# A change to a kernel

A Trainium2 kernel in Tile. Each change is traced through the code before it is run; then its result is given, and at the end why.

## The inputs

From the reference program:

~~~python
D_MODEL = 1024
BATCH = 1
SEQ = 1024
DEPTH = 2
N_A = DEPTH // 2
N_B = DEPTH - N_A
N_VRES = max(N_A - 1, 0)
HEAD_DIM = 64
N_HEADS = D_MODEL // HEAD_DIM
D_FF = 4 * D_MODEL
DECAY_LORA = 64
AAA_LORA = 64
MV_LORA = 32
GATE_LORA = 160
Q_BLOCK = 128
N_MOD = 6
NORM_EPS = 1e-6
GN_EPS = 64e-5
L2_EPS = 1e-12
kernel_name = 'yoco_rwkv7_fox_hybrid'
_drawn_inputs = setup_inputs
def setup_inputs(seed: int = 0) -> dict:
    key = jax.random.key(seed)
    keys = iter(jax.random.split(key, 48))
    f32 = jnp.float32
    def nrm(shape, scale):
        return jax.random.normal(next(keys), shape, f32) * scale
    def unif(shape, lo, hi):
        return jax.random.uniform(next(keys), shape, f32, lo, hi)
    D = D_MODEL
    return {
        'x': nrm((BATCH, SEQ, D), 1.0),
        'c': nrm((BATCH, D), 1.0),
        'mod_w': nrm((DEPTH, D, N_MOD * D), 0.2 * D ** -0.5),
        'mod_b': nrm((DEPTH, N_MOD * D), 0.01),
        'norm_mix_g': 1.0 + nrm((DEPTH, D), 0.02),
        'norm_mlp_g': 1.0 + nrm((DEPTH, D), 0.02),
        'mlp_up': nrm((DEPTH, D, D_FF), D ** -0.5),
        'mlp_down': nrm((DEPTH, D_FF, D), D_FF ** -0.5),
        'rw_mu': unif((N_A, 6, D), 0.0, 1.0),
        'rw_wr': nrm((N_A, D, D), D ** -0.5),
        'rw_wk': nrm((N_A, D, D), D ** -0.5),
        'rw_wv': nrm((N_A, D, D), D ** -0.5),
        'rw_wo': nrm((N_A, D, D), D ** -0.5),
        'rw_w0': unif((N_A, D), -6.0, 0.0),
        'rw_w1': nrm((N_A, D, DECAY_LORA), D ** -0.5),
        'rw_w2': nrm((N_A, DECAY_LORA, D), 0.1 * DECAY_LORA ** -0.5),
        'rw_a0': nrm((N_A, D), 0.1),
        'rw_a1': nrm((N_A, D, AAA_LORA), D ** -0.5),
        'rw_a2': nrm((N_A, AAA_LORA, D), 0.1 * AAA_LORA ** -0.5),
        'rw_g1': nrm((N_A, D, GATE_LORA), D ** -0.5),
        'rw_g2': nrm((N_A, GATE_LORA, D), GATE_LORA ** -0.5),
        'rw_kk': 0.85 + nrm((N_A, D), 0.02),
        'rw_ka': 1.0 + nrm((N_A, D), 0.02),
        'rw_rk': nrm((N_A, N_HEADS, HEAD_DIM), 0.1),
        'rw_lnw': 1.0 + nrm((N_A, D), 0.02),
        'rw_lnb': nrm((N_A, D), 0.01),
        'rw_v0': 1.0 + nrm((N_VRES, D), 0.02),
        'rw_v1': nrm((N_VRES, D, MV_LORA), D ** -0.5),
        'rw_v2': nrm((N_VRES, MV_LORA, D), 0.1 * MV_LORA ** -0.5),
        'kv_norm_g': 1.0 + nrm((D,), 0.02),
        'kv_mod_w': nrm((D, 2 * D), 0.2 * D ** -0.5),
        'kv_mod_b': nrm((2 * D,), 0.01),
        'kv_w': nrm((D, 2 * D + N_HEADS), D ** -0.5),
        'kv_fb': unif((N_HEADS,), 1.0, 5.0),
        'kv_kg': 1.0 + nrm((HEAD_DIM,), 0.02),
        'fx_wqg': nrm((N_B, D, 2 * D), D ** -0.5),
        'fx_qg': 1.0 + nrm((N_B, HEAD_DIM), 0.02),
        'fx_wo': nrm((N_B, D, D), D ** -0.5),
        'final_g': 1.0 + nrm((D,), 0.02),
    }
def setup_inputs(seed=0):
    import zlib
    import numpy as np
    out = dict(_drawn_inputs(seed))
    spreads = {}
    factors = {'norm_mix_g': 2.76,
     'rw_w1': 8.0,
     'rw_w2': 8.0,
     'rw_kk': 4.916,
     'rw_ka': 4.842,
     'rw_lnw': 5.403,
     'rw_lnb': 24.213,
     'kv_norm_g': 8.0,
     'kv_mod_b': 8.0,
     'kv_kg': 8.0,
     'fx_qg': 8.0,
     'final_g': 23.912,
     'norm_mlp_g': 3.259}
    for name, (base, spread) in spreads.items():
        noise = np.random.default_rng([zlib.crc32(name.encode()), seed]).standard_normal(out[name].shape)
        drawn = base * np.exp(spread * noise) if base else spread * noise
        out[name] = __import__('jax').numpy.asarray(drawn.astype(out[name].dtype))
    for name, factor in factors.items():
        out[name] = (out[name] * factor).astype(out[name].dtype)
    return out
~~~

## The kernel

This version passes the check below. Parts that the changes do not touch are left out, as marked.

~~~python
from contextlib import ExitStack
import concourse.bass as bass
import concourse.tile as tile
from concourse import mybir
F32 = mybir.dt.float32
F32R = mybir.dt.float32r
BF16 = mybir.dt.bfloat16
AF = mybir.ActivationFunctionType
ALU = mybir.AluOpType
AX = mybir.AxisListType
PSUM = bass.MemoryType.PSUM
T = 1024
HT = 512
D = 1024
KT = 8
NH = 16
HD = 64
FF = 4096
NCH = 16
EPS = 1e-6
GN_EPS = 64e-5
DECAY = 0.6065306597126334
_COLS = [("modb0", 48), ("modb1", 48), ("kvmodb", 16), ("nmix0", 8), ("nmix1", 8), ("nmlp0", 8), ("nmlp1", 8),
         ("mu", 48), ("a0", 8), ("kk", 8), ("ka", 8), ("rk", 8), ("lnw", 8), ("lnb", 8),
         ("kvg", 8), ("fing", 8), ("kg", 1), ("qg", 1), ("c", 8), ("fb", 1)]
PC = {}
# ... lines 27 to 30 left out
NPRM = _o
_CC = [("ident", 128), ("ones", 128), ("blk", 128), ("tri", 128), ("mask", 128),
       ("maskqk", 128), ("mask16", 64)]
CC = {}
# ... lines 35 to 38 left out
NCST = _o
# ... lines 40 to 44 left out
    def put(n, a):
        c[:, CC[n]:CC[n] + a.shape[1]] = a
# ... lines 47 to 55 left out
class K:
    def __init__(self, tc, ap, dbg=None):
        self.tc, self.nc, self.ap = tc, tc.nc, ap
        self.dbg = dbg or {}
    def tap(self, name, src):
        if name in self.dbg:
            self.nc.sync.dma_start(out=self.dbg[name], in_=src)
    def col(self, name, i=0, n=1):
        o = PC[name] + i
        return self.prm[:, o:o + n]
    def cst(self, name, w=None):
        o = CC[name]
        return self.cs[:, o:o + (w or dict(_CC)[name])]
    def t(self):
        return self.tp.tile([128, HT], F32, name="t", tag="t")
    def bank(self):
        p, tag, n = self.banks[self.nbank % len(self.banks)]
        self.nbank += 1
        return p.tile([128, HT], F32, name=tag, tag=tag, bufs=n)
    def small(self):
        p, tag, n = self.smalls[self.nsmall % len(self.smalls)]
        self.nsmall += 1
        return p.tile([128, HT], F32, name=tag, tag=tag, bufs=n)
    def load_w(self, src, shape=(128, KT, 128)):
        nc = self.nc
        raw = self.wp.tile(list(shape), F32, name="wraw", tag="wraw", bufs=self.NW[0])
        wh = self.wp.tile(list(shape), F32R, name="wh", tag="wh", bufs=self.NW[1])
        wl = self.wp.tile(list(shape), F32R, name="wl", tag="wl", bufs=self.NW[1])
        self.w_load = nc.sync.dma_start(out=raw, in_=src)
        nc.scalar.copy(out=wh, in_=raw)
        self.weng.tensor_tensor(out=wl, in0=raw, in1=wh.bitcast(F32), op=ALU.subtract)
        return wh, wl
    def mm3(self, ps, wh, wl, hs, k, first, last):
        mm = self.nc.tensor.matmul
        for p, (_, hh, hl) in zip(ps, hs):
            mm(out=p, lhsT=wh, rhs=hh[k], start=first, stop=False)
        for p, (_, hh, hl) in zip(ps, hs):
            mm(out=p, lhsT=wh, rhs=hl[k], start=False, stop=False)
        for p, (_, hh, hl) in zip(ps, hs):
            mm(out=p, lhsT=wl, rhs=hh[k], start=False, stop=last)
    def drain(self, g):
        for _ in g:
            pass
    def beside(self, g, other, n):
        due = 0.0
        while True:
            try:
                next(g)
            except StopIteration as e:
                return e.value
            due += n
            self.take(other, int(due))
            due -= int(due)
    def take(self, g, n):
        for _ in range(n):
            next(g, None)
    def proj(self, hs, src, mts, evac, lead=1):
        mts = list(mts)
        for g in [mts[:lead]] + [[m] for m in mts[lead:]]:
            w = [self.load_w(src(m)) for m in g]
            ps = [[self.bank() for _ in hs] for _ in g]
            for js in ([[j] for j in range(len(hs))] if len(g) > 1 else [range(len(hs))]):
                for k in range(KT):
                    for i in range(len(g)):
                        self.mm3([ps[i][j] for j in js], w[i][0][:, k], w[i][1][:, k], [hs[j] for j in js], k, k == 0, k == KT - 1)
                        yield
            for i, m in enumerate(g):
                for p, h in zip(ps[i], hs):
                    evac(m, h[0], p)
    def split(self, out_h, out_l, src, eng=None):
        self.nc.scalar.copy(out=out_h, in_=src)
        (eng or self.nc.vector).tensor_tensor(out=out_l, in0=src, in1=out_h.bitcast(F32), op=ALU.subtract)
    def mod(self, src, n0, bcol, out):
        nc = self.nc
        mp, bufs, n = self.mod_pool
        for c in range(0, D, n):
            acc = mp.tile([128, n], F32, name="modacc", tag="modacc", bufs=2 if bufs > 5 else 1)
            for k in range(KT):
                w = mp.tile([128, n], F32, name="modw", tag="modw", bufs=bufs)
                self.mod_load = nc.sync.dma_start(out=w, in_=src[k * 128:(k + 1) * 128, n0 + c:n0 + c + n])
                ck = self.cact[:, k:k + 1]
                if k == 0:
                    nc.vector.tensor_scalar(out=acc, in0=w, scalar1=ck, scalar2=None, op0=ALU.mult)
                else:
                    nc.vector.scalar_tensor_tensor(out=acc, in0=w, scalar=ck, in1=acc, op0=ALU.mult, op1=ALU.add)
                yield
            ps = self.small()
            for i in range(n // 128):
                nc.tensor.matmul(out=ps[:, i:i + 1], lhsT=acc[:, i * 128:(i + 1) * 128], rhs=self.cst("ones", 1), start=True, stop=True)
            i = c // 128
            nc.vector.tensor_tensor(out=out[:, i:i + n // 128], in0=ps[:, 0:n // 128], in1=self.prm[:, bcol + i:bcol + i + n // 128], op=ALU.add)
            yield
    def layer_mod(self, l, j):
        o = l * 48 + j * 8
        return self.mod(self.ap["modw"][l], j * D, PC[f"modb{l}"] + j * 8, self.md[:, o:o + 8])
    def mdc(self, l, j):
        return self.md[:, l * 48 + j * 8:l * 48 + j * 8 + 8]
    def gains(self, g, sc, out):
        self.nc.vector.scalar_tensor_tensor(out=out, in0=sc, scalar=1.0, in1=g, op0=ALU.add, op1=ALU.mult)
    def newton(self, ps, eps, out, tmp):
        nc = self.nc
        nc.vector.scalar_tensor_tensor(out=tmp, in0=out, scalar=-0.5, in1=out, op0=ALU.mult, op1=ALU.mult)
        nc.vector.scalar_tensor_tensor(out=tmp, in0=ps, scalar=eps, in1=tmp, op0=ALU.add, op1=ALU.mult)
        nc.vector.scalar_tensor_tensor(out=out, in0=tmp, scalar=1.5, in1=out, op0=ALU.add, op1=ALU.mult)
    def rms(self, x, out, groups=(3, 7)):
        self.drain(self.rms_g(x, out, groups))
    def rms_g(self, x, out, groups=(3, 7)):
        nc = self.nc
        ps = self.small()
# ... lines 165 to 177 left out
    def normed(self, x, rs, A, sh, hh, hl):
        nc = self.nc
        for k in range(KT):
            t = self.t()
            nc.vector.scalar_tensor_tensor(out=t, in0=x[k], scalar=A[:, k:k + 1], in1=rs, op0=ALU.mult, op1=ALU.mult)
            nc.scalar.activation(out=hh[k], in_=t, func=AF.Identity, bias=sh[:, k:k + 1])
            nc.vector.scalar_tensor_tensor(out=hl[k], in0=t, scalar=sh[:, k:k + 1], in1=hh[k].bitcast(F32), op0=ALU.add, op1=ALU.subtract)
    def pool(self, es, name, bufs=1, side="left", space=None):
        kw = dict(space=space) if space else {}
        return es.enter_context(self.tc.tile_pool(name=name, bufs=bufs, side=side, **kw))
    def run(self, stop=99):
        tc, nc, ap = self.tc, self.nc, self.ap
        V, S = nc.vector, nc.scalar
        with ExitStack() as es:
            cp = self.cp = self.pool(es, "const")
            self.prm = cp.tile([128, NPRM], F32, name="prm")
            nc.sync.dma_start(out=self.prm, in_=ap["prm"])
            self.cs = cp.tile([128, NCST], F32, name="cs")
            nc.sync.dma_start(out=self.cs, in_=ap["cst"])
            self.eps = cp.tile([128, 1], F32, name="eps")
            V.memset(self.eps, EPS)
            self.gneps = cp.tile([128, 1], F32, name="gneps")
            V.memset(self.gneps, GN_EPS)
            self.ones_d = cp.tile([128, 128], F32, name="ones_d")
            V.memset(self.ones_d, 1.0 / D)
            self.blk_m = cp.tile([128, 128], F32, name="blk_m")
            V.tensor_scalar(out=self.blk_m, in0=self.cst("blk"), scalar1=1.0 / HD, scalar2=None, op0=ALU.mult)
            self.identb = cp.tile([128, 128], BF16, name="identb")
            V.tensor_copy(out=self.identb, in_=self.cst("ident"))
            self.maskqk = cp.tile([128, 128], BF16, name="maskqk")
            V.tensor_copy(out=self.maskqk, in_=self.cst("maskqk"))
            self.cact = cp.tile([128, 8], F32, name="cact")
# ... lines 210 to 212 left out
            self.a0h = cp.tile([128, 8], F32, name="a0h")
            V.tensor_scalar(out=self.a0h, in0=self.col("a0", 0, 8), scalar1=0.5, scalar2=None, op0=ALU.mult)
            self.kah = cp.tile([128, 8], F32, name="kah")
            V.tensor_scalar(out=self.kah, in0=self.col("ka", 0, 8), scalar1=0.5, scalar2=None, op0=ALU.mult)
            self.ka1 = cp.tile([128, 8], F32, name="ka1")
            V.tensor_scalar(out=self.ka1, in0=self.col("ka", 0, 8), scalar1=-0.5, scalar2=1.0, op0=ALU.mult, op1=ALU.add)
            self.qg8 = cp.tile([128, 1], F32, name="qg8")
            V.tensor_scalar(out=self.qg8, in0=self.col("qg"), scalar1=-HD ** -0.5, scalar2=None, op0=ALU.mult)
            self.md = cp.tile([128, 112], F32, name="md")
            self.A = cp.tile([128, 40], F32, name="A")
            self.G = cp.tile([128, 32], F32, name="G")
            dr = es.enter_context(tc.tile_pool(name="dram", bufs=1, space=bass.MemoryType.DRAM))
            dt = lambda n, s, d=F32: dr.tile(s, d, name=n)
# ... lines 226 to 236 left out
            self.tp = self.pool(es, "tmp", 4)
            self.wp = self.pool(es, "wring", 3)
            self.weng = nc.gpsimd
            pg = self.pool(es, "pg", space=PSUM)
            self.banks, self.nbank = [(pg, "pj", 2)], 0
            self.smalls, self.nsmall = [(pg, "pms", 1)], 0
            er = es.enter_context(ExitStack())
            zp = self.pool(er, "zp")
            self.zt = zp.tile([128, T], F32, name="zt")
            self.sv = zp.tile([128, KT, HD], F32, name="sv")
            self.pe = self.pool(er, "pe", space=PSUM)
            el = es.enter_context(ExitStack())
            rest, done, dense = self.phase_rwkv(el)
            units = self.phase_wkv(er, rest, done)
            e1 = es.enter_context(ExitStack())
            ed = es.enter_context(ExitStack())
            eg = es.enter_context(ExitStack())
            x = [None, None]
            wo = lambda m: ap["wo"][m]
            def beside():
                yield from dense
                el.close()
                self.xq = self.pool(e1, "x0", side="right")
                self.hp = self.pool(ed, "hp", 8, side="right")
                self.mid = self.pool(eg, "mid", 3, side="right")
                while self.ngated < KT:
                    yield
                x[0] = self.load_x(self.xq, 0)
                hs = self.gated(0, self.hp)
                yield from self.proj([hs], wo, range(KT), self.residual(x, self.G[:, 0:8]), lead=2)
                yield from self.mlp(x, 0, (0,), self.hp, self.mid)
# ... lines 268 to 271 left out
            if stop <= 2:
                return
            ex = es.enter_context(ExitStack())
            px = self.pool(ex, "px", space=PSUM)
            self.banks = [(pg, "pj", 2)] * 2 + [(px, "pk", 4)] * 4
            self.smalls = [(pg, "pms", 1), (px, "pmt", 1)]
            x[1] = self.load_x(self.pool(es, "x1"), 1)
            e3 = es.enter_context(ExitStack())
            hp2 = self.pool(e3, "hp2", 8)
            eh = es.enter_context(ExitStack())
            hp1 = self.pool(eh, "hp1", 8)
            with ExitStack() as e2:
                self.mod_pool = self.pool(e2, "mp"), 2, D
                hs = self.gated(1, hp1)
                self.take(m0, self.ND[0])
                self.drain(self.proj([hs], wo, range(KT), self.residual(x, self.G[:, 0:8]), lead=2))
                m1 = self.mlp(x, 0, (1,), hp1, md)
                self.take(m1, 2)
                self.take(m0, self.ND[1])
                self.drain(m0)
                self.take(m1, 40)
                def mods():
                    for j in range(6):
                        yield from self.layer_mod(1, j)
                    for j in range(2):
                        yield from self.mod(ap["kvmodw"], j * D, PC["kvmodb"] + j * 8, self.md[:, 96 + j * 8:104 + j * 8])
                self.beside(mods(), m1, self.NMD)
                for o, j in ((16, 2), (24, 5)):
                    V.tensor_scalar(out=self.G[:, o:o + 8], in0=self.mdc(1, j), scalar1=1.0, scalar2=None, op0=ALU.add)
                self.gains(self.col("nmix1", 0, 8), self.mdc(1, 1), self.A[:, 16:24])
                self.gains(self.col("nmlp1", 0, 8), self.mdc(1, 4), self.A[:, 24:32])
                self.gains(self.col("kvg", 0, 8), self.md[:, 104:112], self.A[:, 32:40])
                self.take(m1, 100)
                rs = self.rs = [xq.tile([128, HT], F32, name=f"rs{j}") for j in range(2)]
                self.rms(x[0], rs[0])
# ... lines 307 to 316 left out
            def queries():
                yield from self.query(q0, ev)
                q1 = self.norm_half(x, 1, rs[1], self.A[:, 16:24], self.mdc(1, 0), hp)
                yield from self.query(q1, ev)
# ... lines 321 to 329 left out
    def norm_half(self, x, j, rs, A, sh, hp):
        hh = [hp.tile([128, HT], F32R, name="hh", tag="hh") for k in range(KT)]
        hl = [hp.tile([128, HT], F32R, name="hl", tag="hl") for k in range(KT)]
        self.normed(x[j], rs, A, sh, hh, hl)
        return j, hh, hl
    N0 = 17
    NR = 4
    NMD = 4.5
    SG = 2
    EF = 1
    NG8 = 0.8
    UA = 7
    UC = 10
    NMW = 5
    NMA = 7
    KL = 4
    RP = 0
    MK = 0
    KA = 16
    NS0 = 40
    NS = 1.5
    NA = 2.2
    NW = (2, 2)
    NB = 5.4
    NC = 3
    NP = (3, 3, 3)
    PR = 2.2
    NG = 2
    ND = (20, 40)
    GATE = True
    def tap_x(self, x, stop, at):
        if stop == at:
            for j in range(2):
                for k in range(KT):
                    self.nc.sync.dma_start(out=self.ap["out"][k][:, j * HT:(j + 1) * HT], in_=x[j][k])
        return stop == at
    def load_x(self, pool, j):
        x = [pool.tile([128, HT], F32, name=f"x{j}{k}") for k in range(KT)]
        for k in range(KT):
            self.nc.sync.dma_start(out=x[k], in_=self.ap["xT"][k][:, j * HT:(j + 1) * HT])
        return x
    def phase_rwkv(self, es):
        tc, nc, ap = self.tc, self.nc, self.ap
        V, S, G = nc.vector, nc.scalar, nc.gpsimd
# ... lines 374 to 376 left out
        al = hp1.tile([64, T], F32, name="al")
        def lw(ns, k):
            t = hp1.tile([128, 160], F32, name="lw", tag="lw", bufs=3)
            o = 0
            for n in ns:
                w = ap[n].shape[2]
                nc.sync.dma_start(out=t[:, o:o + w], in_=ap[n][:, k])
                o += w
            return t
        h = [None, [hp1.tile([128, HT + 1], F32, name=f"hb{k}") for k in range(KT)]]
        eh = ExitStack()
        hp0 = self.pool(eh, "h0", side="right")
        h[0] = [hp0.tile([128, HT + 1], F32, name=f"ha{k}") for k in range(KT)]
# ... lines 390 to 394 left out
        with ExitStack() as ex:
            xp = self.pool(ex, "xin")
            x = [self.load_x(xp, 0), None]
            rs = [xp.tile([128, HT], F32, name=f"rs{j}") for j in range(2)]
            def norm_g(j):
                for k in range(KT):
                    if j == 0:
                        G.memset(h[0][k][:, 0:1], 0.0)
                    else:
                        G.tensor_copy(out=h[1][k][:, 0:1], in_=h[0][k][:, HT:HT + 1])
                    t = self.t()
                    V.scalar_tensor_tensor(out=t, in0=x[j][k], scalar=self.A[:, k:k + 1], in1=rs[j], op0=ALU.mult, op1=ALU.mult)
                    S.activation(out=h[j][k][:, 1:], in_=t, func=AF.Identity, bias=self.mdc(0, 0)[:, k:k + 1])
                    yield
# ... lines 409 to 417 left out
            def second():
                x[1] = self.load_x(xp, 1)
                yield from self.rms_g(x[1], rs[1])
                yield from norm_g(1)
# ... lines 422 to 425 left out
            def mods():
                for i in (2, 3, 4, 5):
                    yield from self.layer_mod(0, i)
                V.tensor_scalar(out=self.G[:, 0:8], in0=self.mdc(0, 2), scalar1=1.0, scalar2=None, op0=ALU.add)
                V.tensor_scalar(out=self.G[:, 8:16], in0=self.mdc(0, 5), scalar1=1.0, scalar2=None, op0=ALU.add)
                self.gains(self.col("nmlp0", 0, 8), self.mdc(0, 4), self.A[:, 8:16])
# ... lines 432 to 446 left out
        def done():
            self.banks, self.smalls = banks, smalls
            self.take(v, self.N0)
            eh.close()
        def dense():
            yield from v
            yield from self.lora_wa(h, 1, lw, al)
            for i in (1, 2, 0):
                yield from self.stream(h, 1, i, xj, ev, al)
            yield from self.lora_g(h, 1, lw)
        def rest():
            for _ in self.both(self.lora_g(h, 0, lw), r, 3):
                self.take(m, 1)
                yield
            self.drain(m)
        return rest(), done, dense()
    def both(self, a, b, n):
        for _ in a:
            yield
            for _ in range(n):
                if next(b, 0) is None:
                    yield
        yield from b
    def lora_wa(self, h, j, lw, al):
        nc, S = self.nc, self.nc.scalar
        s = slice(j * HT, (j + 1) * HT)
        ps = self.bank()
        for k in range(KT):
            w = lw(("w1", "a1"), k)
            xx = self.shift(h[j][k])
            for i, o in ((1, 0), (4, 64)):
                nc.tensor.matmul(out=ps[o:o + 64], lhsT=w[:, o:o + 64], rhs=self.mix(h[j][k], xx, i, k), start=k == 0, stop=k == KT - 1)
                yield
        S.activation(out=self.zt[0:64, s], in_=ps[0:64], func=AF.Tanh)
        S.copy(out=al[:, s], in_=ps[64:128])
    def lora_g(self, h, j, lw):
        nc, S = self.nc, self.nc.scalar
        s = slice(j * HT, (j + 1) * HT)
        ps = [self.bank() for _ in range(2)]
# ... lines 486 to 496 left out
    def stream(self, h, half, which, xj, ev, al, lead=2):
        nc, ap = self.nc, self.ap
        V, S, PE = nc.vector, nc.scalar, nc.tensor
# ... lines 500 to 502 left out
        def e(n, b=2):
            return ev.tile([128, HT], F32, name=n, tag=n, bufs=b)
        def evac_v(m, j, ps):
# ... lines 506 to 512 left out
            mean = ev.tile([128, 8], F32, name="vm", tag="vm")
# ... lines 514 to 520 left out
        def evac_r(m, j, ps):
            v = e("e0")
            S.copy(out=v, in_=ps)
            nc.sync.dma_start(out=self.Rd[m][:, s], in_=v)
        st = []
        def evac_k(m, j, ps):
# ... lines 527 to 539 left out
            for m, kr, kk in st:
                a2, at, kp = ev.tile([64, 128], F32, name="a2", tag="a2"), e("e2", 1), e("e3", 1)
# ... lines 542 to 554 left out
        for k in range(KT):
            x = self.mix(h[j][k], self.shift(h[j][k]), mu, k)
            a = xj.tile([128, HT], F32R, name="xh", tag="xh")
            b = xj.tile([128, HT], F32R, name="xl", tag="xl")
# ... lines 559 to 562 left out
    def shift(self, h):
        xx = self.t()
        self.nc.gpsimd.tensor_tensor(out=xx, in0=h[:, 0:HT], in1=h[:, 1:HT + 1], op=ALU.subtract)
        return xx
    def mix(self, h, xx, j, k):
        o = self.t()
        self.nc.vector.scalar_tensor_tensor(out=o, in0=xx, scalar=self.col("mu", j * 8 + k), in1=h[:, 1:HT + 1], op0=ALU.mult, op1=ALU.add)
        return o
    def phase_wkv(self, es, rest, done):
        tc, nc, ap = self.tc, self.nc, self.ap
        V, S, G, PE = nc.vector, nc.scalar, nc.gpsimd, nc.tensor
        ident = self.cst("ident")
        H = (slice(0, 64), slice(64, 128))
        C = 8
        W = C * HD
        def where(u):
            j, g, q = u // 8, u % 8 // 2, u % 2
            return j, 2 * g, slice(j * HT + q * 256, j * HT + (q + 1) * 256)
        two = lambda a: a.rearrange("p (q t) -> p q t", q=2)
        pair = lambda d, p, ts: d[p:p + 2, :, ts].rearrange("q p t -> p q t")
        wa, pool = self.pool(es, "wkva", 2), {}
        def lng(n, shape, bufs=2):
            return pool["s"].tile(shape, F32, name=n, tag=n, bufs=bufs)
        def erl(n, shape, bufs=2):
            return wa.tile(shape, F32, name=n, tag=n, bufs=bufs)
        def bank(n, bufs=1):
            return (self.pe if n == "pe" else pool["p"]).tile([128, 512], F32, name=n, tag=n, bufs=bufs)
        P = erl("P", [128, C, HD + 1], 1)
# ... lines 591 to 594 left out
        mask = self.cst("mask")[:, None, :]
        c3 = lambda a: a.rearrange("p (c t) -> p c t", t=HD)
        def each(lhs, rhs, rows=64, r0=0, o0=0, n=64, ps=None):
            ps = ps if ps is not None else bank("pl", 2)
            for c in range(C):
                for e in range(2):
                    b, o = e * 64 + r0, e * 64 + o0
                    PE.matmul(out=ps[o:o + rows, c * n:(c + 1) * n], lhsT=lhs(b, c), rhs=rhs(b, c), start=True, stop=True)
                if c == 3 and n == 64:
                    yield
            yield
            return ps[:, 0:C * n].rearrange("p (c t) -> p c t", t=n)
        def early(u, w):
# ... lines 608 to 613 left out
            for i, src in enumerate((self.bd, self.kpd)):
                for q in range(2):
                    nc.sync.dma_start(out=bk[:, q * 4:(q + 1) * 4, i], in_=src[p + q, :, ts].rearrange("p (c t) -> p c t", t=HD))
            nc.sync.dma_start(out=two(ar[:, 1].rearrange("p c t -> p (c t)")), in_=pair(self.Rd, p, ts))
            Pi = erl("sg", [128, W], self.SG)
            ps = bank("pe")
            for q in range(2):
                PE.matmul(out=ps[:, q * 256:(q + 1) * 256], lhsT=w2[:, q], rhs=self.zt[0:65, ts], start=True, stop=True)
            yield
            S.activation(out=Pi, in_=ps, func=AF.Tanh, scale=0.5)
            G.tensor_scalar(out=Pi, in0=Pi, scalar1=0.5, scalar2=0.5, op0=ALU.mult, op1=ALU.add)
            V.tensor_tensor_scan(out=Pi, data0=carry, data1=Pi, initial=0.0, op0=ALU.mult, op1=ALU.add)
            S.activation(out=P[:, :, 1:], in_=c3(Pi), func=AF.Exp, scale=-DECAY)
            S.activation(out=Pi, in_=Pi, func=AF.Exp, scale=DECAY)
            pc = erl("pc", [128, C], 3)
            G.tensor_copy(out=pc, in_=P[:, :, HD])
            V.scalar_tensor_tensor(out=bk[:, :, 0], in0=bk[:, :, 0], scalar=0.5, in1=c3(Pi), op0=ALU.mult, op1=ALU.mult)
            V.scalar_tensor_tensor(out=ar[:, 0], in0=ar[:, 0], scalar=-1.0, in1=P[:, :, 0:64], op0=ALU.mult, op1=ALU.mult)
            lb = erl("lb", [128, C, HD])
            ps = yield from each(lambda b, c: bk[b:b + 64, c, 0], lambda b, c: ar[b:b + 64, 0, c], ps=bank("pe"))
            V.tensor_tensor(out=lb, in0=ps, in1=mask[:, :, 0:64].broadcast_to([128, C, HD]), op=ALU.mult)
            nc.sync.dma_start(out=self.Ld[u], in_=lb)
            kr = erl("sg", [128, W], self.SG)
            for i in range(2):
                q = slice(i * 4, i * 4 + 4)
                V.scalar_tensor_tensor(out=c3(kr)[:, q], in0=bk[:, q, 1], scalar=self.col("rk", p + i), in1=ar[:, 1, q], op0=ALU.mult, op1=ALU.mult)
            G.tensor_tensor(out=bk[:, :, 1], in0=bk[:, :, 1], in1=c3(Pi), op=ALU.mult)
            G.tensor_tensor(out=ar[:, 1], in0=ar[:, 1], in1=P[:, :, 1:], op=ALU.mult)
            lblk = erl("lblk", [64, 16, 16], 1)
            for h in range(2):
# ... lines 644 to 658 left out
        def late(u, w):
# ... lines 660 to 669 left out
            for q in range(2):
                nc.sync.dma_start(out=uv[64:128, q * 4:(q + 1) * 4], in_=self.Vd[ts, (p + q) * 128:(p + q + 1) * 128].rearrange("(c s) (e d) -> s c e d", s=64, d=HD))
            sc = lng("sc", [128, C, 2, 2, HD])
            for q in range(2):
                pss = [bank("pl", 2) for e in range(2)]
                for c in range(4):
                    for e in range(2):
                        PE.matmul(out=pss[e][:, c * 128:(c + 1) * 128], lhsT=bk[H[e], q * 4 + c].rearrange("p i t -> p (i t)"), rhs=ar[H[e], :, q * 4 + c], start=True, stop=True)
                    if c % 2:
                        yield
                for e in range(2):
                    V.tensor_tensor(out=sc[:, q * 4:(q + 1) * 4, e].rearrange("p c i t -> p c (i t)"), in0=pss[e].rearrange("p (c t) -> p c t", t=128),
                                    in1=mask.broadcast_to([128, 4, 128]), op=ALU.mult)
            ps = bank("pl", 2)
            for c in range(C):
                for e in range(2):
                    PE.matmul(out=ps[H[e], c * HD:(c + 1) * HD], lhsT=sc[64:128, c, e, 0], rhs=uv[64:128, c, e], start=True, stop=True)
                if c % 4 == 3:
                    yield
            xk = sc[:, :, 0, 0]
            S.copy(out=xk, in_=c3(ps))
            x1 = lng("x1", [128, C, HD], 1)
            ps = yield from each(lambda b, c: lb[b:b + 64, c], lambda b, c: dn[b:b + 64, c])
            V.tensor_tensor(out=x1, in0=ps, in1=self.cst("mask16")[:, None, :].broadcast_to([128, C, HD]), op=ALU.mult)
            ps = yield from each(lambda b, c: dT[b:b + 32, c, 0:32], lambda b, c: x1[b:b + 32, c, 0:32], rows=32, n=32)
            for e in range(2):
                r = slice(e * 64, e * 64 + 32)
                V.tensor_tensor(out=ta[r], in0=ps[r], in1=dn[r, :, 0:32], op=ALU.add)
            ps = yield from each(lambda b, c: x1[b:b + 64, c], lambda b, c: dT[b:b + 64, c])
            V.tensor_tensor(out=tt, in0=ps, in1=dT, op=ALU.add)
            x2 = lng("x2", [128, C, 32], 1)
            ps = yield from each(lambda b, c: lb[b:b + 32, c, 32:64], lambda b, c: ta[b:b + 32, c], rows=32, o0=32, n=32)
            for e in range(2):
                r = slice(e * 64 + 32, e * 64 + 64)
# ... lines 704 to 723 left out
        def chain(u, w):
            j, p, ts = where(u)
            ar, uv, sc, xk, bkt, tt, pc = (w[n] for n in ("ar", "uv", "sc", "xk", "bkt", "tt", "pc"))
            yp = bank("py")
            old = self.sv[:, p:p + 2]
            begin, end = ts.start == 0, ts.stop == T
            of = lambda a: a.rearrange("p (q c) d -> p q c d", q=2)
            pc, xk = pc.rearrange("p (q c) -> p q c", q=2), of(xk)
            us = [of(uv[0:64, :, e]) for e in range(2)]
            def small(n, bufs=2):
                return lng(n, [128, 2, HD], bufs)
            def scaled(st, c):
                sp = small("sp")
                G.tensor_tensor(out=sp, in0=st, in1=pc[:, :, c:c + 1].broadcast_to([128, 2, HD]), op=ALU.mult)
                return sp
            def state():
                return bank("pq")[:, 0:128].rearrange("p (q d) -> p q d", q=2)
            def both(ps, lhs, rhs, start, stop):
                for e in range(2):
                    ins = PE.matmul(out=ps[H[e]], lhsT=lhs[H[e]], rhs=rhs[H[e]], start=start, stop=stop)
                return ins
            st = None if begin else old
            sp = None if begin else scaled(old, 0)
            for c in range(4):
                first, last = begin and c == 0, end and c == 3
                ys = [yp[:, (q * 4 + c) * HD:(q * 4 + c + 1) * HD] for q in range(2)]
                xs = xk[:, :, c]
                if not first:
                    ps = state()
                    for q in range(2):
                        ins = both(ps[:, q], ar[:, 0, q * 4 + c], st[:, q], True, True)
                    for q in range(2):
                        both(ys[q], st[:, q], ar[:, 1, q * 4 + c], c + q == 0, False)
                    x = small("xs")
                    ins2 = V.tensor_tensor(out=x, in0=ps, in1=xs, op=ALU.add)
                    xs = x
                    yield ins, ins2
                ps = state()
                for q in range(2):
                    ins = both(ps[:, q], tt[:, q * 4 + c], xs[:, q], True, True)
                S.copy(out=us[0][:, :, c], in_=ps[H[0]])
                yield ins, V.tensor_copy(out=us[1][:, :, c], in_=ps[H[1]])
                ins2 = None
                if not last:
                    ps = state()
                    st = small("st", 3) if c < 3 else old
                    for q in range(2):
                        for e in range(2):
                            PE.matmul(out=ps[H[e], q], lhsT=bkt[:, q * 4 + c, e], rhs=uv[:, q * 4 + c, e], start=True, stop=True)
                        if first:
                            ins2 = V.tensor_scalar(out=st[:, q], in0=ps[:, q], scalar1=pc[:, q, c:c + 1], scalar2=None, op0=ALU.mult)
                        else:
                            ins2 = V.scalar_tensor_tensor(out=st[:, q], in0=ps[:, q], scalar=pc[:, q, c:c + 1], in1=sp[:, q], op0=ALU.mult, op1=ALU.add)
                    if c < 3:
                        sp = scaled(st, c + 1)
                for q in range(2):
                    for e in range(2):
# ... lines 781 to 812 left out
        def step(gens):
            for _ in range(self.NR):
                for g in gens:
                    g[2] += g[1] / self.NR
                    while g[2] >= 1:
                        g[2] -= 1
                        next(g[0], None)
        def units(beside):
# ... lines 821 to 825 left out
            pool["d"] = [(pool["s"].tile([128, C, HD], F32, name=f"dn{i}", bufs=1), pool["s"].tile([128, C, HD], F32, name=f"dT{i}", bufs=1)) for i in range(2)]
# ... lines 827 to 832 left out
                def prep():
                    if self.EF and u + 2 < 2 * KT:
                        yield from early(u + 2, ws[u + 2])
                    if u + 1 < 2 * KT:
                        yield from late(u + 1, ws[u + 1])
                    if not self.EF and u + 2 < 2 * KT:
                        yield from early(u + 2, ws[u + 2])
# ... lines 840 to 857 left out
    def gated(self, j, hp):
        hh, hl = [], []
        for k in range(KT):
            t = self.t()
            self.nc.sync.dma_start(out=t, in_=self.yd[k][:, j * HT:(j + 1) * HT])
            hh.append(hp.tile([128, HT], F32R, name="hh", tag="hh"))
            hl.append(hp.tile([128, HT], F32R, name="hl", tag="hl"))
            self.split(hh[k], hl[k], t)
        return j, hh, hl
    def residual(self, x, gain):
        def evac(m, j, ps):
            self.nc.vector.scalar_tensor_tensor(out=x[j][m], in0=ps, scalar=gain[:, m:m + 1], in1=x[j][m], op0=ALU.mult, op1=ALU.add)
        return evac
    def out_fox(self, x, j, hp):
        hh, hl = [], []
        for k in range(KT):
            t = self.t()
            self.nc.sync.dma_start(out=t, in_=self.od[k][:, j * HT:(j + 1) * HT])
            hh.append(hp.tile([128, HT], F32R, name="hh", tag="hh"))
            hl.append(hp.tile([128, HT], F32R, name="hl", tag="hl"))
            self.split(hh[k], hl[k], t)
        yield from self.proj([(j, hh, hl)], lambda m: self.ap["fwo"][m], range(KT), self.residual(x, self.G[:, 16:24]))
    def mlp(self, x, l, js, hp, md):
        nc, ap = self.nc, self.ap
        hs = []
        for j in js:
            rs = md.tile([128, HT], F32, name="mr", tag="mr", bufs=2)
            yield from self.rms_g(x[j], rs)
            hs.append(self.norm_half(x, j, rs, self.A[:, 8 + 16 * l:16 + 16 * l], self.mdc(l, 3), hp))
        gain = self.G[:, 8 + 16 * l:16 + 16 * l]
        mid = {}
        def up(c):
            def evac(m, j, ps):
                h = mid[m, j] = md.tile([128, HT], F32R, name="mh", tag="mh"), md.tile([128, HT], F32R, name="ml", tag="ml")
                r = md.tile([128, HT], F32, name="mr", tag="mr", bufs=2)
                nc.scalar.activation(out=r, in_=ps, func=AF.Relu)
                nc.vector.tensor_tensor(out=r, in0=ps, in1=r, op=ALU.mult)
                self.split(*h, r)
            yield from self.proj(hs, lambda m: ap["up"][l][m], range(c * 2, c * 2 + 2), evac, lead=2 if c == 0 else 1)
        def down(c):
            ms = [[(j, [mid[c * 2 + k, j][0] for k in range(2)], [mid[c * 2 + k, j][1] for k in range(2)]) for j in js]][0]
            evac = self.residual(x, gain)
            for q in range(2):
                wh, wl = self.load_w(ap["down"][l][c * 2 + q], (128, 2, 4, 128))
                for i in range(4):
                    ps = [self.bank() for _ in js]
                    for k in range(2):
                        self.mm3(ps, wh[:, k, i], wl[:, k, i], ms, k, k == 0, k == 1)
                        yield
                    for j, p in zip(js, ps):
                        evac(q * 4 + i, j, p)
        yield from up(0)
        for c in range(1, 16):
            yield from up(c)
            yield from down(c - 1)
        yield from down(15)
    def evac_norm(self, ev, dst, gain, n):
        nc = self.nc
        V, S, PE = nc.vector, nc.scalar, nc.tensor
        st = []
        def f(m, j, ps):
            sq = ev.tile([128, HT], F32, name="sq", tag="sq", bufs=3)
# ... lines 920 to 922 left out
            st.append((m, j, ps, pn, ev.tile([128, HT], F32, name="rn", tag="rn", bufs=3), sq))
# ... lines 924 to 929 left out
            for m, j, ps, pn, rn, sq in st:
                self.newton(pn, self.eps, rn, sq)
                V.scalar_tensor_tensor(out=sq, in0=ps, scalar=gain, in1=rn, op0=ALU.mult, op1=ALU.mult)
                o = [ev.tile([128, HT], F32R, name=t, tag=t) for t in ("qh", "ql")]
# ... lines 934 to 938 left out
    def query(self, hs, ev):
        nc = self.nc
        norm = self.evac_norm(ev, self.Qd, self.qg8, 1)
        def evac(m, j, ps):
            if m < KT:
                return norm(m, j, ps)
            o = ev.tile([128, HT], F32, name="sq", tag="sq", bufs=3)
            nc.scalar.activation(out=o, in_=ps, func=AF.Tanh, scale=0.5)
            nc.vector.tensor_scalar(out=o, in0=o, scalar1=0.5, scalar2=0.5, op0=ALU.mult, op1=ALU.add)
            nc.sync.dma_start(out=self.Gd[m - KT][:, j * HT:(j + 1) * HT], in_=o)
        yield from self.proj([hs], lambda m: self.ap["wqg"][m], [m for i in range(KT) for m in (i, KT + i)], evac)
    def phase_kv(self, x, rs, kv, hp1, q, ev):
        tc, nc, ap = self.tc, self.nc, self.ap
        V, S, PE = nc.vector, nc.scalar, nc.tensor
        ident = self.cst("ident")
        with ExitStack() as es:
# ... lines 955 to 957 left out
            def er(n, b=2):
                return ev.tile([128, HT], F32R, name=n, tag=n, bufs=b)
            norm = self.evac_norm(ev, self.K2d, self.col("kg"), 2)
            def evac(m, j, ps):
                if m < KT:
                    return norm(m, j, ps)
                m -= KT
                v = ev.tile([128, HT], F32, name="sq", tag="sq", bufs=3)
                S.copy(out=v, in_=ps)
                pt = self.small()
                for i in range(4):
                    PE.transpose(out=pt[:, i * 128:(i + 1) * 128], in_=v[:, i * 128:(i + 1) * 128], identity=ident)
                pt = pt.rearrange("p (a e d) -> p a e d", e=2, d=HD)
                for e2, n in ((0, "qh"), (1, "ql")):
                    o = er(n).rearrange("p (a i d) -> p a i d", i=2, d=HD)
                    S.copy(out=o[:, :, e2], in_=pt[:, :, e2])
                    V.tensor_tensor(out=o[:, :, 1 - e2], in0=pt[:, :, e2], in1=o[:, :, e2].bitcast(F32), op=ALU.subtract)
                    nc.sync.dma_start(out=self.V2d[m * 2 + e2][:, j * 4:(j + 1) * 4], in_=o.rearrange("p a i d -> p a (i d)").bitcast(F32))
# ... lines 976 to 983 left out
            fx = fp.tile([NH, T], F32, name="fx", bufs=1)
            fa = fp.tile([NH, T], F32, name="fa", bufs=1)
# ... lines 986 to 995 left out
            lf = fp.tile([128, 8, NH], F32, name="lf", tag="lf", bufs=1)
# ... lines 997 to 1002 left out
            tot = fp.tile([128, 9, NH], F32, name="tot", tag="tot", bufs=1)
# ... lines 1004 to 1007 left out
            F = fp.tile([128, 128], F32, name="F", bufs=1)
            V.tensor_tensor(out=F, in0=pc[:, 0:128], in1=tot[:, 0:8].rearrange("p a h -> p (a h)"), op=ALU.add)
            nf = fp.tile([128, 2, 128], F32, name="nf", tag="nf", bufs=1)
            nr = fp.tile([128, 128], F32R, name="nr", tag="nr", bufs=1)
# ... lines 1012 to 1025 left out
    def phase_fox(self, q, pg):
        with ExitStack() as ea:
            wp = self.pool(ea, "att0", 2)
            psa = self.pool(ea, "psa", 1, space=PSUM)
            self.banks = [(pg, "pj", 2)]
            self.smalls = [(pg, "pms", 1)]
            self.take(q, self.NF0)
            self.beside(self.attend(0, wp, psa), q, self.NQ)
            self.drain(q)
    def phase_out(self, x, hp, pg, es):
        with ExitStack() as em:
            md = self.pool(em, "mid1", 3, side="right")
            def first():
                yield from self.out_fox(x, 0, hp)
                yield from self.mlp(x, 1, (0,), hp, md)
            m0 = first()
            with ExitStack() as ea:
                wp = self.pool(ea, "att1", 2)
                psa = self.pool(ea, "psa1", 1, space=PSUM)
                self.beside(self.attend(1, wp, psa), m0, self.NM)
            px = self.pool(es, "px2", space=PSUM)
            self.banks = [(pg, "pj", 2)] * 2 + [(px, "pk", 4)] * 4
            self.smalls = [(pg, "pms", 1), (px, "pmt", 1)]
            hp1 = self.pool(es, "hp1", 8)
            md1 = self.pool(es, "mid2", 6)
            self.take(m0, self.NF)
            self.drain(self.out_fox(x, 1, hp1))
            m1 = self.mlp(x, 1, (1,), hp1, md1)
            self.take(m1, 2)
            self.drain(m0)
        self.take(m1, 100)
        fin = self.pool(es, "fin", 8)
        self.beside(self.phase_final(x, 0, fin), m1, 4)
        self.drain(m1)
        self.drain(self.phase_final(x, 1, fin))
    LK = 3
    NK = 32
    NF0 = 16
    NQ = 1.6
    NM = 2.4
    NF = 36
    def attend(self, half, wp, psa):
        tc, nc = self.tc, self.nc
        V, S, G, PE = nc.vector, nc.scalar, nc.gpsimd, nc.tensor
# ... lines 1070 to 1073 left out
        def load(h):
            p, e = divmod(h, 2)
            rows = slice(e * 64, (e + 1) * 64)
            kh = wp.tile([128, nk], F32R, name="kh", tag="kh")
            qs = wp.tile([128, HT], F32R, name="qs", tag="qs")
            ka = wp.tile([66, nk], F32R, name="ka", tag="ka")
            qa = wp.tile([66, HT], F32R, name="qa", tag="qa")
            va = wp.tile([128, nk // 128, 128], F32R, name="va", tag="va")
# ... lines 1082 to 1090 left out
        def scores(ops, t, l, Ps):
# ... lines 1092 to 1099 left out
            m = wp.tile([128, 2], F32, name="m", tag="m", bufs=4)
            for i in range(ns):
                o = psa.tile([128, 512], F32, name="ps", tag="ps", bufs=2)
# ... lines 1103 to 1110 left out
            P = wp.tile([128, (half * 4 + 2 * j + 2) * 128], F32, name=f"P{b}", tag=f"P{b}")
# ... lines 1112 to 1118 left out
        po2 = psa.tile([128, 512], F32, name="po")
        def values(ops, j, Ps, o, e, then):
# ... lines 1121 to 1136 left out
            for k in range(0, n, 2):
                pt = psa.tile([128, 512], F32, name="pt", tag="pt", bufs=2)
# ... lines 1139 to 1141 left out
                th = wp.tile([128, 512], F32R, name="th", tag="th", bufs=2 + half)
                tl = wp.tile([128, 512], F32R, name="tl", tag="tl", bufs=2 + half)
# ... lines 1144 to 1148 left out
        def finish(h, l, o):
# ... lines 1150 to 1152 left out
            r1 = wp.tile([128, 4], F32, name="r1", tag="r1")
# ... lines 1154 to 1156 left out
            r = wp.tile([4, 128], F32, name="r", tag="r")
# ... lines 1158 to 1161 left out
            rb = wp.tile([128, HT], F32, name="rb", tag="rb", bufs=1)
            g = wp.tile([128, HT], F32, name="g", tag="g", bufs=1)
# ... lines 1164 to 1171 left out
        for h in range(NH):
            e = h % 2
            nxt = load(h + 1) if h + 1 < NH else None
            if e == 0:
                o = wp.tile([128, HT], F32, name="og", tag="og")
            l = wp.tile([128, 2, 4], F32, name="l", tag="l")
# ... lines 1178 to 1188 left out
    def phase_final(self, x, j, pool):
# ... lines 1190 to 1192 left out
        y = [pool.tile([128, HT], F32, name="yf", tag="yf") for k in range(n)]
# ... lines 1194 to 1196 left out
        for k in [i for p in zip(range(n), range(n, 2 * n)) for i in p] + list(range(2 * n, KT)):
# ... lines 1198 to 1201 left out
            else:
                t = pool.tile([128, HT], F32, name="yf", tag="yf")
                nc.vector.scalar_tensor_tensor(out=t, in0=x[j][k], scalar=self.col("fing", k), in1=rs, op0=ALU.mult, op1=ALU.mult)
            nc.sync.dma_start(out=self.ap["out"][k][:, j * HT:(j + 1) * HT], in_=t)
def layout(inputs):
# ... lines 1207 to 1209 left out
    def colp(v):
        return v.reshape(-1, 128).T
    def packw(w):
        k, m = w.shape
        return c(w.reshape(k // 128, 128, m // 128, 128).transpose(2, 1, 0, 3))
    prm = np.zeros((128, NPRM), np.float32)
    def put(n, a):
        prm[:a.shape[0], PC[n]:PC[n] + a.shape[1]] = a
# ... lines 1218 to 1227 left out
    put("kg", np.tile(g["kv_kg"], 2)[:, None])
    put("qg", np.tile(g["fx_qg"][0], 2)[:, None])
# ... lines 1230 to 1248 left out
def kernel(**inputs):
# ... lines 1250 to 1254 left out
    for n, a in layout(inputs).items():
        arrays[f"in_{n}_dram"] = a
        ap[n] = nc.dram_tensor(f"in_{n}_dram", a.shape, mybir.dt.from_np(a.dtype), kind="ExternalInput").ap()
    ap["out"] = nc.dram_tensor("out_0_dram", [KT, 128, T], F32, kind="ExternalOutput").ap()
# ... lines 1259 to 1263 left out
TCKW = dict(schedule_with_timeline_sim=True)
~~~

## The check

Each version is built for the chip and then run in the instruction-level simulator with its race detector on. The run must end, and the outputs must be finite and agree with the reference within bounds. A version can fail by a data race, a semaphore race, a deadlock, NaN or inf, wrong values, a read of memory that it has not written, or a refusal by the build. The simulator fills memory that was never written with NaN and refuses most reads of bytes that still belong to an earlier tile. Tile gives a tile its slot at its first write; tiles of one tag take their slots in the order in which the code first writes them, while other ready work may be reordered; a deadlock over slots is found when the kernel is built. The race detector takes semaphore waits and drains, with what follows from them, as order. Queue order serves between TensorE's matmuls and transposes, except in the row-tile case below; on another engine it does not order a compute instruction's write after an earlier compute instruction's read, whatever the distance. It also counts as data races, when nothing orders them, two engines on one PSUM bank and 32-partition quadrant, reads included; two matmuls from different row tiles of one tiling mode into one bank and quadrant; and two Pool instructions in which different Q7 cores both read or both write the same 16 partitions, the cores being counted from each operand's start partition. A wait on an engine's compute instruction covers its earlier compute instructions. Most reads of SBUF or PSUM bytes last written under another tensor's name are refused, padding included.

## Change 1, to the kernel above

~~~diff
--- before.py
+++ after.py
@@ -630,8 +630,14 @@
             V.scalar_tensor_tensor(out=bk[:, :, 0], in0=bk[:, :, 0], scalar=0.5, in1=c3(Pi), op0=ALU.mult, op1=ALU.mult)
             V.scalar_tensor_tensor(out=ar[:, 0], in0=ar[:, 0], scalar=-1.0, in1=P[:, :, 0:64], op0=ALU.mult, op1=ALU.mult)
             lb = erl("lb", [128, C, HD])
-            ps = yield from each(lambda b, c: bk[b:b + 64, c, 0], lambda b, c: ar[b:b + 64, 0, c], ps=bank("pe"))
-            V.tensor_tensor(out=lb, in0=ps, in1=mask[:, :, 0:64].broadcast_to([128, C, HD]), op=ALU.mult)
+            ps = bank("pe")
+            for c in range(4):
+                for q in range(2):
+                    for e in range(2):
+                        PE.matmul(out=ps[H[e ^ q], (q * 4 + c) * HD:(q * 4 + c + 1) * HD], lhsT=bk[H[e], q * 4 + c, 0], rhs=ar[H[e], 0, q * 4 + c], start=True, stop=True)
+                if c % 2:
+                    yield
+            V.tensor_tensor(out=lb, in0=c3(ps), in1=mask[:, :, 0:64].broadcast_to([128, C, HD]), op=ALU.mult)
             nc.sync.dma_start(out=self.Ld[u], in_=lb)
             kr = erl("sg", [128, W], self.SG)
             for i in range(2):
@@ -683,7 +689,7 @@
             ps = bank("pl", 2)
             for c in range(C):
                 for e in range(2):
-                    PE.matmul(out=ps[H[e], c * HD:(c + 1) * HD], lhsT=sc[64:128, c, e, 0], rhs=uv[64:128, c, e], start=True, stop=True)
+                    PE.matmul(out=ps[H[e ^ c // 4], c * HD:(c + 1) * HD], lhsT=sc[64:128, c, e, 0], rhs=uv[64:128, c, e], start=True, stop=True)
                 if c % 4 == 3:
                     yield
             xk = sc[:, :, 0, 0]
@@ -738,9 +744,9 @@
                 return sp
             def state():
                 return bank("pq")[:, 0:128].rearrange("p (q d) -> p q d", q=2)
-            def both(ps, lhs, rhs, start, stop):
+            def both(ps, lhs, rhs, start, stop, i=0, o=0):
                 for e in range(2):
-                    ins = PE.matmul(out=ps[H[e]], lhsT=lhs[H[e]], rhs=rhs[H[e]], start=start, stop=stop)
+                    ins = PE.matmul(out=ps[H[e ^ o]], lhsT=lhs[H[e ^ i]], rhs=rhs[H[e ^ i]], start=start, stop=stop)
                 return ins
             st = None if begin else old
             sp = None if begin else scaled(old, 0)
@@ -751,7 +757,7 @@
                 if not first:
                     ps = state()
                     for q in range(2):
-                        ins = both(ps[:, q], ar[:, 0, q * 4 + c], st[:, q], True, True)
+                        ins = both(ps[:, q], ar[:, 0, q * 4 + c], st[:, q], True, True, o=q)
                     for q in range(2):
                         both(ys[q], st[:, q], ar[:, 1, q * 4 + c], c + q == 0, False)
                     x = small("xs")
@@ -760,7 +766,7 @@
                     yield ins, ins2
                 ps = state()
                 for q in range(2):
-                    ins = both(ps[:, q], tt[:, q * 4 + c], xs[:, q], True, True)
+                    ins = both(ps[:, q], tt[:, q * 4 + c], xs[:, q], True, True, i=q)
                 S.copy(out=us[0][:, :, c], in_=ps[H[0]])
                 yield ins, V.tensor_copy(out=us[1][:, :, c], in_=ps[H[1]])
                 ins2 = None
~~~

### Trace

1. The diff, hunk by hunk.
 - `early`: the `each(...)` call that fills the "pe" bank becomes an inline loop over `c` in 0..3, `q`, `e`. The output is `ps[H[e ^ q], (q*4+c)*HD : ...]` and the operands are `bk[H[e], q*4+c, 0]` and `ar[H[e], 0, q*4+c]`. The multiply into `lb` now reads `c3(ps)`.
 - `late`: the matmuls that make `xk` write `ps[H[e ^ c // 4]]` of a "pl" bank. The operands are unchanged.
 - `both` in `chain`: two new arguments, `i` (input half) and `o` (output half), with default 0.
 - `chain`, state product: `o=q` in a "pq" bank.
 - `chain`, `tt` product: `i=q` in a "pq" bank.

2. Shapes and indices in `early`. `bank("pe")` is a [128, 512] fp32 tile, one 2 KiB bank. For c=0 the columns are 0:64 (q=0) and 256:320 (q=1). For c=3 they are 192:256 and 448:512. All 8 blocks in both halves are written: 4·2·2 = 16 matmuls, the same number as `each` issued. `c3(ps)` is [128, 8, 64], equal to the masked operand and to `lb`. The operands are 2-D 64×64 slices, both starting at the same partition. The read of `ps` covers only written bytes.

3. Yield count in `early`. `each` with n=64 yields after c == 3 and once more at the end, two in all. The new loop yields after c=1 and c=3, also two. The interleaving weights therefore see the same count, and no tile was added, so slot order and space do not move.

4. Do the values still agree? In `lb`, blocks c=0..3 keep head e in half e, while blocks 4..7 hold it in half 1−e. `late` uses `lb[b:b+64, c]` with `dn[b:b+64, c]`, then `x1` with `dT`, always half with the same half. The lines that build `dn` and `dT` from `lblk` are left out. If they treat each half and block alike, `tt` comes out swapped for q=1.
 `xk` is swapped the same way: c // 4 equals q there, so head e of q=1 lands in H[1−e].
 In `chain`, the state product for q=1 reads half e of `ar` and `st` and writes H[1−e], which lines up with the swapped `xs` in `V.tensor_tensor(out=x, in0=ps, in1=xs, ...)`. The `tt` product with i=1 then reads H[1−e] of both `tt` and `xs` and writes H[e], so `us[0]` gets head 0 and `us[1]` head 1. On the printed lines the permutation undoes itself.

5. Can `start=True` clear a partial sum? Each changed product is a single matmul with start and stop both True in its own columns. Clearing the bank's bits leaves data intact, as the Trainium skill's page on PSUM states. The `yp` group, which does accumulate, calls `both` with i = o = 0 and lives in the "py" bank. Nothing is lost there.

6. Row tiles in `late`. The changed matmuls have `lhsT=sc[64:128, c, e, 0]` and `rhs=uv[64:128, c, e]`, so K starts at partition 64 for both e and every c. For c=0, e=0 the output is H[0]; for c=4, e=0 it is H[1]. The row tile is always the one at 64 and only the column tile changes. No quadrant sees a second row tile, so queue order covers these writes.

7. Row tiles in `early`, before the change. `each` has b = e·64 + r0 and o = e·64 + o0, so the row tile at 0 wrote only partitions 0–63 and the row tile at 64 only 64–127. Each quadrant had one row tile.
 After the change, c=0 issues:
 - q=0, e=0: rows 0–63 → partitions 0–63, columns 0:64.
 - q=0, e=1: rows 64–127 → partitions 64–127, columns 0:64.
 - q=1, e=0: rows 0–63 → partitions 64–127, columns 256:320.
 - q=1, e=1: rows 64–127 → partitions 0–63, columns 256:320.
 The second and third are adjacent instructions in one 64×64 tiling mode, from row tiles 64 and 0, into the same bank and quadrants 2 and 3. The first and fourth do the same in quadrants 0 and 1.

8. Is there any order between those two? They have disjoint columns, so no data dependence joins them, and no other engine's instruction stands between them. The `yield` comes only after c odd. It hands control to another generator at trace time and sets no wait. The check lets queue order serve between TensorE instructions except across row tiles of one tiling mode in one bank and quadrant. The Trainium skill's PSUM page says different row tiles may not access one bank at once and that software must synchronise them; measured, such a pair raises a collision or gives silently wrong sums. Disjoint columns do not help, since the conflict goes by bank and quadrant. Tile gives same-engine TensorE pairs queue order only and names this very case as the one it does not make safe. The suspicion therefore stands: the pair is unordered on every schedule. The same repeats for c=1, 2, 3; at c=3 the columns are 192:256 against 448:512.

9. `chain`, state product with o=q, reached from the second chunk on. q=0 writes row tile 0 → H[0] and row tile 64 → H[1]. q=1 then writes row tile 0 → H[1] and row tile 64 → H[0], in columns 64:128 of the same "pq" bank. This is the same conflict.

10. `chain`, `tt` product with i=q. q=0, e=0 reads rows 0–63 into H[0]. q=1, e=0 reads rows 64–127 into H[0], columns 64:128, in one "pq" bank. The conflict repeats. The readers, `S.copy` on H[0] and `V.tensor_copy` on H[1], use different quadrants and follow the matmuls by dependence, so they add nothing.

11. Other outcomes. Operands start at 0 or 64 and match, so a build refusal has no printed cause. No slot or semaphore was added, so a deadlock has no cause either. Values depend on left-out lines, among them those for `dn`, `dT` and the mask's two halves. The certain fault is the row-tile conflict, met first in `early` of the first unit, on whatever schedule. The forecast is a data race on the "pe" bank.

Verdict before the run: it fails with a data race (chance of passing: 4 in 100).

### Result

The version failed with a data race.

~~~text
PsumBankConflict: PSUM bank conflict (core 0): PE WRITE(pe_1189) and the earlier PE WRITE(pe_1189) both use PSUM bank 3, partitions 64-95, and nothing orders them: the earlier instruction is PE instruction #300 and engine PE is only synchronized with PE instructions through #265. PSUM collision: two Tensor Engine matmuls from different row tiles (stationary operands at SBUF partitions 64 and 0, tiling mode 64x64) write the same PSUM bank quadrant (partitions 64-127 and 64-127) without ordering. The PE array runs different row tiles of one tiling mode concurrently; on trn2 this is NRT error 1004 (PSUM_COLLISION) at 4 or more fp32 columns per matmul and silently wrong sums at 1-2 columns.
Prior Instruction I-1191 :  PE Matmult out=[dt.float32@pe_1189_set+32768:[[512, 64], [1, 64]]] in=[dt.float32@ar_1142_set+65536:[[1024, 64], [1, 64]], dt.float32@bk_1143_set+65536:[[1024, 64], [1, 64]]] start_tensor_calc=True stop_tensor_calc=True tile_size=(64, 64) tile_position=(64, 64) 
Current Instruction I-1192 :  PE Matmult wait:S[DMAHW5_49]>=208 out=[dt.float32@pe_1189_set+33024:[[512, 64], [1, 64]]] in=[dt.float32@ar_1142_set+256:[[1024, 64], [1, 64]], dt.float32@bk_1143_set+512:[[1024, 64], [1, 64]]] start_tensor_calc=True stop_tensor_calc=True tile_size=(64, 64) tile_position=(0, 64) 
~~~

## Why change 1 failed

Another version passed the same check. Against the failing version (the hunks that bear on the fault; 8 others are left out):

~~~diff
--- before.py
+++ after.py
@@ -630,14 +641,8 @@
             V.scalar_tensor_tensor(out=bk[:, :, 0], in0=bk[:, :, 0], scalar=0.5, in1=c3(Pi), op0=ALU.mult, op1=ALU.mult)
             V.scalar_tensor_tensor(out=ar[:, 0], in0=ar[:, 0], scalar=-1.0, in1=P[:, :, 0:64], op0=ALU.mult, op1=ALU.mult)
             lb = erl("lb", [128, C, HD])
-            ps = bank("pe")
-            for c in range(4):
-                for q in range(2):
-                    for e in range(2):
-                        PE.matmul(out=ps[H[e ^ q], (q * 4 + c) * HD:(q * 4 + c + 1) * HD], lhsT=bk[H[e], q * 4 + c, 0], rhs=ar[H[e], 0, q * 4 + c], start=True, stop=True)
-                if c % 2:
-                    yield
-            V.tensor_tensor(out=lb, in0=c3(ps), in1=mask[:, :, 0:64].broadcast_to([128, C, HD]), op=ALU.mult)
+            ps = yield from each(lambda b, c: bk[b:b + 64, c, 0], lambda b, c: ar[b:b + 64, 0, c], ps=bank("pe"))
+            V.tensor_tensor(out=lb, in0=ps, in1=mask[:, :, 0:64].broadcast_to([128, C, HD]), op=ALU.mult)
             nc.sync.dma_start(out=self.Ld[u], in_=lb)
             kr = erl("sg", [128, W], self.SG)
             for i in range(2):
@@ -689,7 +694,7 @@
             ps = bank("pl", 2)
             for c in range(C):
                 for e in range(2):
-                    PE.matmul(out=ps[H[e ^ c // 4], c * HD:(c + 1) * HD], lhsT=sc[64:128, c, e, 0], rhs=uv[64:128, c, e], start=True, stop=True)
+                    PE.matmul(out=ps[H[e], c * HD:(c + 1) * HD], lhsT=sc[64:128, c, e, 0], rhs=uv[64:128, c, e], start=True, stop=True)
                 if c % 4 == 3:
                     yield
             xk = sc[:, :, 0, 0]
@@ -744,9 +749,9 @@
                 return sp
             def state():
                 return bank("pq")[:, 0:128].rearrange("p (q d) -> p q d", q=2)
-            def both(ps, lhs, rhs, start, stop, i=0, o=0):
+            def both(ps, lhs, rhs, start, stop):
                 for e in range(2):
-                    ins = PE.matmul(out=ps[H[e ^ o]], lhsT=lhs[H[e ^ i]], rhs=rhs[H[e ^ i]], start=start, stop=stop)
+                    ins = PE.matmul(out=ps[H[e]], lhsT=lhs[H[e]], rhs=rhs[H[e]], start=start, stop=stop)
                 return ins
             st = None if begin else old
             sp = None if begin else scaled(old, 0)
@@ -757,7 +762,7 @@
                 if not first:
                     ps = state()
                     for q in range(2):
-                        ins = both(ps[:, q], ar[:, 0, q * 4 + c], st[:, q], True, True, o=q)
+                        ins = both(ps[:, q], ar[:, 0, q * 4 + c], st[:, q], True, True)
                     for q in range(2):
                         both(ys[q], st[:, q], ar[:, 1, q * 4 + c], c + q == 0, False)
                     x = small("xs")
@@ -766,7 +771,7 @@
                     yield ins, ins2
                 ps = state()
                 for q in range(2):
-                    ins = both(ps[:, q], tt[:, q * 4 + c], xs[:, q], True, True, i=q)
+                    ins = both(ps[:, q], tt[:, q * 4 + c], xs[:, q], True, True)
                 S.copy(out=us[0][:, :, c], in_=ps[H[0]])
                 yield ins, V.tensor_copy(out=us[1][:, :, c], in_=ps[H[1]])
                 ins2 = None
~~~

The `early` hunk makes the output half depend on `e ^ q` while the operands stay in `H[e]`. At c=0, q=0, e=1, I-1191 writes from the row tile at 64. Its output offset 32768 = 64·512 is partition 64, column 0. Next, at q=1, e=0, I-1192 reads operands at offsets 256 and 512, in the row tile at 0. It writes at 33024 = 32768 + 256, which is partition 64, column 256. Both hit bank 3, partitions 64-127, from different row tiles of the 64x64 mode. Disjoint columns give no data dependence. The semaphore wait on I-1192 is for a DMA, and PE is synchronized with PE only through #265, so it does not order #300.

The deciding rule is in the message and in the Trainium skill's PSUM page: TensorE queue order does not serve across row tiles of one tiling mode that write one PSUM bank and quadrant, and software must order them.

Restoring `each(...)` ties half e to half e, so each quadrant has one row tile. The restored products in `chain` do the same. This is a cure. The other restored lines, in `late` and the signature of `both`, only undo the matching permutation.

A chip would be harmed: the PSUM page and the message give error 1004 for such a pair at 4 or more fp32 columns, and here there are 64.

The trace in hindsight. Steps 7 and 8 decided it. Step 7's "The second and third are adjacent instructions" is exactly I-1191 and I-1192, with row tiles 64 and 0 and columns 0:64 and 256:320. Step 6 clears `late` by its fixed `sc[64:128, ...]` operand, and the code agrees. Step 4's value argument rests on left-out lines for `dn` and `dT`; the run stopped earlier, so the values are not run. Steps 9 and 10 name further conflicts in the "pq" banks. They follow from the code but are not run, and the passing version has neither, since it restores both products. The result settles step 8's doubt whether anything orders the pair.

To carry over. When a change permutes the partition half of a matmul's output against its operands, list the row tile and the output quadrant of each neighbouring matmul in that bank. Two row tiles of one tiling mode on one bank and quadrant need an order beyond the TensorE queue, even with disjoint columns.
